# A change to a kernel

A Trainium2 kernel in raw Bass. Each change is traced through the code before it is run; then its result is given, and at the end why.

## The inputs

From the reference program:

~~~python
D_MODEL = 2048
BATCH = 1
SEQ = 256
DEPTH = 1
CHUNK = 64
HG_HEADS = 8
HG_DK = 128
HG_DV = 128
HG_WIDTH = HG_HEADS * HG_DV
AT_HEADS = 16
AT_DH = 64
AT_WIDTH = AT_HEADS * AT_DH
LEFT_CHUNKS = 8
BAND = (LEFT_CHUNKS + 1) * CHUNK
REL_CLIP = 256
N_REL = 2 * REL_CLIP + 1
D_FF = 4 * D_MODEL
N_BRANCH = 2
EPS = 1e-6
D_IN = 4 * HG_WIDTH + 3 * AT_WIDTH + N_BRANCH * D_MODEL
SPLIT_POINTS = (HG_WIDTH, 2 * HG_WIDTH, 3 * HG_WIDTH, 4 * HG_WIDTH,
                4 * HG_WIDTH + AT_WIDTH, 4 * HG_WIDTH + 2 * AT_WIDTH, 4 * HG_WIDTH + 3 * AT_WIDTH)
N_META = 16
GRID_W = 64
Q_BLOCK = 128
HEAD_DIM = 128
MIX_WIDTH = D_MODEL
A_WIDTH = MIX_WIDTH // 2
A_HEADS = A_WIDTH // HEAD_DIM
A_KV_HEADS = 2
A_GROUP = A_HEADS // A_KV_HEADS
B_WIDTH = MIX_WIDTH - A_WIDTH
B_V_DIM = HEAD_DIM
B_QK_DIM = HEAD_DIM // 2
B_HEADS = B_WIDTH // B_V_DIM
ROPE_THETA = 10000.0
NORM_EPS = 1e-6
A_Q_COLS = A_HEADS * HEAD_DIM
A_KV_COLS = A_KV_HEADS * HEAD_DIM
A_GATE_COLS = A_WIDTH
def setup_inputs(seed=0):
    out = dict(first_inputs(seed))
    for name, value in second_inputs(seed + 1).items():
        if name != "x":
            out[name + "_2"] = value
    return out
def setup_inputs(seed=0):
    import zlib
    import numpy as np
    out = dict(_drawn_inputs(seed))
    spreads = {}
    factors = {'hg_norm_w': 6.973,
     'rel_bias': 6.157,
     'norm_mix_w': 4.584,
     'norm_mlp_w': 2.704,
     'q_norm_g_2': 8.0,
     'k_norm_g_2': 8.0,
     'lambda_q1_2': 3.106,
     'subln_g_2': 4.403,
     'post_norm_g_2': 3.845}
    for name, (base, spread) in spreads.items():
        noise = np.random.default_rng([zlib.crc32(name.encode()), seed]).standard_normal(out[name].shape)
        drawn = base * np.exp(spread * noise) if base else spread * noise
        out[name] = __import__('jax').numpy.asarray(drawn.astype(out[name].dtype))
    for name, factor in factors.items():
        out[name] = (out[name] * factor).astype(out[name].dtype)
    return out
~~~

## The kernel

This version passes the check below. Parts that the changes do not touch are left out, as marked.

~~~python
import math
from contextlib import ExitStack
import numpy as np
import concourse.bass as bass
from concourse import mybir
ACT = mybir.ActivationFunctionType
ALU = mybir.AluOpType
AX = mybir.AxisListType
F32 = mybir.dt.float32
F32R = mybir.dt.float32r
P = 128
D = 2048
T = 256
NT = T // P
META = 16
TM = T + META
KT = D // P
HG = 8
AH = 16
DH = 64
N_REL = 513
REL_CLIP = 256
H2 = 8
# ... lines 24 to 26 left out
CW = 512
CK = 2
NC = KT // CK
SLOTS = 4
LEAD = 4
C_IN = 0
G_IN = 22
C_BR = C_IN + G_IN * NC
C_OUT = C_BR + 4 * NC
C_FF = C_OUT + 4 * NC
QUARTERS = 4
C_IN2 = C_FF + QUARTERS * 8 * NC
# ... lines 39 to 42 left out
SETS_BEFORE_2 = (G_IN + 8 + 4 + 32) // 2
# ... lines 44 to 48 left out
B_UNITS = H2 * NT
UNITS = 2 * B_UNITS
# ... lines 51 to 57 stand in the diff
    if 0 <= pos < B_UNITS:
        return pos
# ... lines 60 to 62 left out
def program(nc, x, w_in, lb_logits, hg_norm_w, rel_bias, w_branch_a, w_branch_b, w_out, norm_mix_w,
# ... lines 64 to 66 left out
    with ExitStack() as ctx:
        def sb(name, shape, dt=F32):
            return ctx.enter_context(nc.sbuf_tensor(name, shape, dt))
        def sem(name):
            return ctx.enter_context(nc.semaphore(name))
        raw = sb("raw", [P, SLOTS, CK, CW])
        whi = sb("whi", [P, SLOTS, CK, CW], F32R)
        wlo = sb("wlo", [P, SLOTS, CK, CW], F32R)
        xhi = sb("xhi", [P, KT, TM], F32R)
        xlo = sb("xlo", [P, KT, TM], F32R)
        ident = sb("ident", [P, P])
        ones = sb("ones", [P, P])
# ... lines 79 to 84 stand in the diff
        gvec = sb("gvec", [P, 4])
        subg = sb("subg", [P, 1])
        lamv = sb("lamv", [P, 4, DH])
        lams = sb("lams", [P, 8])
        eps_t = sb("eps_t", [P, 1])
        ss = sb("ss", [P, 16])
        sq = sb("sq", [P, 3, NT, 4])
        rstd = sb("rstd", [P, 16])
# ... lines 93 to 99 left out
        ps = ctx.enter_context(nc.psum_tensor("ps", [P, 8, 512], F32))
        def at(name, kib, shape, dt=F32):
            with ExitStack() as tmp:
                if kib:
                    tmp.enter_context(nc.sbuf_tensor(name + "_pad", [P, int(kib * 256)], F32))
                return tmp.enter_context(nc.sbuf_tensor(name, shape, dt))
        x_nat = at("x_nat", 32, [P, NT, D])
        meta_nat = at("meta_nat", 80, [META, D])
        junk = at("junk", 72, [P, D])
# ... lines 109 to 114 stand in the diff
        aq = at("aq", 32, [P, HG, T])
        ak = at("ak", 40, [P, HG, T])
        av = at("av", 48, [P, NT, AH * DH])
# ... lines 118 to 135 left out
        prob_t = at("prob_t", 112.5, [P, 2, 3 * P])
        part_a = at("part_a", 88, [P, 4, T])
# ... lines 138 to 143 stand in the diff
        fin_w = at("fin_w", 80, [P, D])
        kb = at("kb", 0, [P, H2, TM])
        qb = at("qb", 8.5, [P, H2, T])
        v_nat = at("v_nat", 17, [P, 10, NT, P])
# ... lines 148 to 156 stand in the diff
        qg = at("qg", 96, [P, 4, TM])
        qsq = at("qsq", 100.25, [P, 4, TM])
        qrot = at("qrot", 104.5, [P, 4, TM])
        p2 = at("p2", 108.75, [P, 4, 2, TM])
        ob2 = at("ob2", 0, [P, H2, T])
# ... lines 162 to 171 left out
        pe_done = sem("pe_done")
        set_free = [sem(f"set_free{i}") for i in range(2)]
        kvb_free = sem("kvb_free")
        x_in = [sem("x_in0"), sem("x_in1")]
        ident_in, mixw_in, c_in, meta_in = [sem(n) for n in ("ident_in", "mixw_in", "c_in", "meta_in")]
        mask_in, h_in, finw_in, postw_in = [sem(n) for n in ("mask_in", "h_in", "finw_in", "postw_in")]
        rel_in = [sem("rel_in0"), sem("rel_in1")]
        rel_ready = sem("rel_ready")
        n_ss, n_sum, n_sd, n_rs, n_un0, n_un1, n_tr, n_hi = [sem(n) for n in (
# ... lines 181 to 186 stand in the diff
        m_ss, m_sd, m_un, m_tr, m_hi, meta_ready, m_w = [sem(n) for n in ("m_ss", "m_sd", "m_un", "m_tr", "m_hi", "meta_ready", "m_w")]
        e_sig = sem("e_sig")
        dve_step = sem("dve_step")
        sp_turn = sem("sp_turn")
        hg_s, hg_m, hg_acc, hg_q, hg_k, hg_g = [sem(n) for n in ("hg_s", "hg_m", "hg_acc", "hg_q", "hg_k", "hg_g")]
        hg_o, hg_os, hg_o2, hg_ss, hg_sd, hg_rs, hg_t, hg_y, hg_hi, ya_ready = [sem(n) for n in (
# ... lines 193 to 198 left out
        nr_ev, nr_ss, nr_sd, nr_rs, nr_rot, nr_sin, nr_cos, nr_done = [sem(n) for n in (
            "nr_ev", "nr_ss", "nr_sd", "nr_rs", "nr_rot", "nr_sin", "nr_cos", "nr_done")]
# ... lines 201 to 211 left out
        def pset(s):
            return ps[:, 2 * s:2 * s + 2, :].rearrange("p b (x c) -> p (b x) c", x=2)
        misc = ps[:, 4:8, :]
        def spread(a, *dims):
            return bass.AP(a.tensor, a.offset, [list(a.ap[0])] + [list(d) for d in dims])
        def row_all(w, n):
            return bass.AP(w.tensor, w.offset, [[0, P], [1, n]])
        def set_needs():
            n = [SETS_BEFORE_2 + 3] * 2
            need = {}
            for j in range(5, G_IN2):
                s = (j - 5) % 2
                need[j] = n[s]
                n[s] += 1
                if j == 5:
# ... lines 227 to 232 stand in the diff
            def chunk(c0, k, src):
                if not isinstance(c0, int) or c0 + k >= SLOTS:
                    sp.wait_ge(wlo_ready, c0 + k - SLOTS + 1)
                    sp.sem_inc(sp_turn, 1)
                sp.dma_start(raw[:, k % SLOTS], src).then_inc(raw_in[k % SLOTS], 16)
            def rows(w, k, cols):
                return w[:, CK * k:CK * k + CK, cols]
# ... lines 240 to 276 left out
        def _(pe):
            mm = nc.tensor.matmul
            def chunk_t(c0, k, kt0, xh, xl, outs, n, first, last, shared=True):
                pe.wait_ge(wlo_ready, c0 + k + 1)
                for j in range(CK):
                    kt = kt0 + j
                    for b in range(4):
                        cols = slice(b * P, (b + 1) * P)
                        for i, (w, v) in enumerate(((whi, xh), (whi, xl), (wlo, xh))):
                            start = first and j == 0 and i == 0 and (b % 2 == 0 or not shared)
                            ins = mm(outs[b], w[:, k % SLOTS, j, cols], v[:, kt, 0:n], start=start,
                                     stop=last and j == CK - 1 and i == 2, skip_group_check=True)
                ins.then_inc(pe_done, 1)
            def chunk_n(c0, k, kt0, xh, xl, s, first, last):
                pe.wait_ge(wlo_ready, c0 + k + 1)
                for j in range(CK):
                    kt = kt0 + j
                    for t in range(NT):
                        toks = slice(t * P, (t + 1) * P)
                        for i, (v, w) in enumerate(((xh, whi), (xh, wlo), (xl, whi))):
                            ins = mm(ps[:, 2 * s + t, :], v[:, kt, toks], w[:, k % SLOTS, j, :],
                                     start=first and j == 0 and i == 0,
                                     stop=last and j == CK - 1 and i == 2, skip_group_check=True)
# ... lines 300 to 312 stand in the diff
                                                  normed[:, t, kt * P:(kt + 1) * P], ident[:])
                    if kt % 2 == 1:
                        ins.then_inc(n_tr, 1)
            def turn_meta():
                pe.wait_ge(m_un, 1)
                for kt in range(KT):
                    ins = nc.tensor.transpose(ps[:, 3, kt * META:(kt + 1) * META],
# ... lines 320 to 326 stand in the diff
                    pe.wait_ge(hg_q, level)
                if level > 1:
                    pe.wait_ge(hg_k, level - 1)
                if level < LEVELS - 1:
                    for i in range(HG * NT):
                        hd, toks = i // NT, slice((i % NT) * P, (i % NT + 1) * P)
                        ins = mm(misc[:, i // 4, (i % 4) * P:(i % 4 + 1) * P], kr[:, hd, toks],
                                 qp[:, hd, toks], start=True, stop=True)
                else:
                    for hd in range(HG):
                        ins = mm(misc[:, hd // 4, (hd % 4) * P:(hd % 4 + 1) * P], kr[:, hd, 0:P],
# ... lines 338 to 415 left out
            with pe.Fori(0, 4) as n:
                c0 = C_BR + NC * n
                for s, (yh, yl) in enumerate(((ya_hi, ya_lo), (yb_hi, yb_lo))):
                    pe.wait_ge(set_free[s], G_IN // 2 + n)
                    if s == 1:
# ... lines 421 to 451 stand in the diff
                else:
                    pe.wait_ge(vt_c[b % 2], (b - 4) // 2 + 1)
                o = ps[:, 4 + b % 4, :]
                nc.tensor.transpose(o[:, 0:P], v_t[:, b, 0:P], ident[:])
                nc.tensor.transpose(o[:, P:T], v_t[:, b, P:T], ident[:])
                nc.tensor.transpose(o[0:META, T:T + P], v_t[:, b, T:TM], ident[:]).then_inc(vt_t[b % 2], 1)
            def rope_squares(n, s):
                pe.wait_ge(nr_ev, 2 * n + 1)
                if n == 0:
                    pe.wait_ge(set_free[0], SETS_BEFORE_2 + 3)
                    pe.wait_ge(set_free[1], SETS_BEFORE_2 + 3)
                for i in range(2):
                    src = qsq[:, i, :] if n == 0 else qsq[:, 2 * i:2 * i + 2, 0:T]
                    w = TM if n == 0 else 2 * T
                    ins = mm(ps[:, 2 * s + i, 0:w], ones[:], src, start=True, stop=True)
# ... lines 467 to 472 stand in the diff
                    ins = mm(ps[:, 2 * s + i, 0:w], turn[:], src, start=True, stop=True)
                ins.then_inc(nr_rot, 1)
            def scores(u):
                hd, t = divmod(u % B_UNITS, NT)
# ... lines 477 to 532 left out
            pe.wait_ge(c_in, 16 * N_CONST)
            for j in range(G_IN2):
                c0 = C_IN2 + NC * j
                kv = j < 5
                if kv and j % 2 == 0:
                    for s in range(2):
# ... lines 539 to 544 stand in the diff
                else:
                    s = (j - 5) % 2
                    pe.wait_ge(set_free[s], need2[j])
# ... lines 548 to 553 stand in the diff
                        values_turn(2 * (k - 1))
                        values_turn(2 * (k - 1) + 1)
                    for n, jn in enumerate((5, 8, 9)):
                        if j == jn and k == 1:
                            rope_squares(n, (1, 0, 1)[n])
                        if j == jn and k == 4:
# ... lines 560 to 565 stand in the diff
                    for k in range(NC):
                        mixer = 1 if k < NC // 2 else 0
                        pe.wait_ge((ya2_ready, yb2_ready)[mixer], 1 + k % (NC // 2) // 2)
                        chunk_n(C_OUT2 + 2 * NC * i + NC * s, k, CK * (k % (NC // 2)), yt_hi[mixer], yt_lo[mixer],
                                s, k == 0, k == NC - 1)
        @block.scalar
        def _(act):
            f = nc.scalar.activation
            def split_hi(c0, k):
                act.wait_ge(raw_in[k % SLOTS], 4 * c0 + 16 * (k // SLOTS + 1))
                if not isinstance(c0, int) or c0 + k >= SLOTS:
                    act.wait_ge(pe_done, c0 + k - SLOTS + 1)
# ... lines 578 to 592 stand in the diff
                act.wait_ge(x_in[t], 16)
                for i in range(4):
                    cols = slice(i * CW, (i + 1) * CW)
# ... lines 596 to 602 stand in the diff
                act.wait_ge(meta_in, 16)
                act.wait_ge(n_hi, KT)
                f(junk[0:META, :], meta_nat[:], ACT.Square, accum_out=ss[0:META, 8:9]).then_inc(m_ss, 1)
                act.wait_ge(m_ss, 1)
                f(ss[0:META, 8:9], ss[0:META, 8:9], ACT.Sqrt, bias=eps_t[0:META], scale=1.0 / D).then_inc(m_sd, 1)
# ... lines 608 to 611 left out
            def sigmoid(dst, s, done):
                f(dst, pset(s), ACT.Sigmoid).then_inc(done, 1)
# ... lines 614 to 682 left out
            with act.Fori(0, 4) as n:
                for k in range(NC):
# ... lines 685 to 705 stand in the diff
                    dst = (ya_hi, yb_hi)[g // 2]
                    f(dst[:, 4 * (g % 2):4 * (g % 2) + 4, :], relu2[:], ACT.Copy).then_inc(up_hi, 1)
# ... lines 708 to 751 stand in the diff
                f(v_meta[:, b, :], ps[0:META, 4 + b % 4, T:T + P], ACT.Copy).then_inc(vt_c[1], 1)
            def rope_root(n, s):
                act.wait_ge(nr_ss, n + 1)
                if n == 0:
                    dst, src = qsq[:, 0:2, :], ps[:, 2 * s:2 * s + 2, 0:TM]
                else:
                    dst, src = qsq[:, :, 0:T], pset(s)
# ... lines 759 to 775 left out
            def side(pos):
# ... lines 777 to 780 left out
                if POS_BN < pos <= POS_BN + 4:
                    i = pos - POS_BN - 1
                    act.wait_ge(bn_ss, i + 1)
                    f(obr[:, 2 * i:2 * i + 2, :], ps[:, 4 + i, :].rearrange("p (x c) -> p x c", x=2), ACT.Sqrt,
                      bias=eps_t[:], scale=1.0 / P).then_inc(bn_sd, 1)
            def y_upper(mixer, i, src, ready, done):
                act.wait_ge(ready, i + 1)
                f(yt_hi[mixer][:, 4 * i:4 * i + 4, :], src[:, 4 * i:4 * i + 4, :], ACT.Copy).then_inc(done, 1)
# ... lines 789 to 794 stand in the diff
                        if j == jn and k == 2:
                            rope_root(n, (1, 0, 1)[n])
# ... lines 797 to 817 left out
        def _(dve):
            tt, ts, stt = nc.vector.tensor_tensor, nc.vector.tensor_scalar, nc.vector.scalar_tensor_tensor
            steps = [0]
            def own(ins):
                steps[0] += 1
                ins.then_inc(dve_step, 1)
                dve.wait_ge(dve_step, steps[0])
# ... lines 825 to 841 stand in the diff
            nc.vector.memset(eps_t[:], EPS).then_inc(setup, 1)
# ... lines 843 to 849 stand in the diff
                dve.wait_ge(c_in, 16 * N_CONST)
                own(tt(lbs[:, 0], lbt[:, 0], lbt[:, 1], ALU.max))
                own(tt(lbt[:, 0], lbt[:, 0], lbs[:, 0], ALU.subtract))
                tt(lbt[:, 1], lbt[:, 1], lbs[:, 0], ALU.subtract).then_inc(lb_max, 1)
# ... lines 854 to 859 stand in the diff
                own(nc.vector.reciprocal(rstd[0:META, 8:9], ss[0:META, 8:9]))
                ts(meta_nat[:], meta_nat[:], rstd[0:META, 8:9], None, ALU.mult).then_inc(m_un, 1)
                dve.wait_ge(lb_exp, 1)
                own(tt(lbs[:, 1], lbe[:, 0], lbe[:, 1], ALU.add))
# ... lines 864 to 981 left out
            with dve.Fori(0, 4) as n:
                c0 = C_BR + NC * n
# ... lines 984 to 986 left out
                tt(part_a[:], pset(0), gates[:, bass.ds(4 * n, 4), :], ALU.mult).then_inc(set_free[0], 1)
                for k in range(4, 8):
                    split_lo(c0, LEAD + k)
                dve.wait_ge(pe_done, c0 + 8)
                tt(part_b[:], pset(1), gates[:, bass.ds(4 * n + 16, 4), :], ALU.mult).then_inc(set_free[1], 1)
                dve.wait_ge(br_hi, n + 1)
# ... lines 993 to 1014 stand in the diff
                    tt(dl[:, bs, :], relu2[:], dh[:, bs, :], ALU.subtract).then_inc(up_ready, 1)
# ... lines 1016 to 1043 stand in the diff
                nc.vector.tensor_copy(v_meta[:, b, :], ps[0:META, 4 + b % 4, T:T + P]).then_inc(vt_c[0], 1)
            def rope_inverse(n, i):
                dve.wait_ge(nr_sd, n + 1)
                v = qsq[:, i:i + 1, :] if n == 0 else qsq[:, 2 * i:2 * i + 2, 0:T]
                nc.vector.reciprocal(v, v).then_inc(nr_rs, 1)
            def rope_sin(n, s):
                dve.wait_ge(nr_rot, n + 1)
                if n == 0:
                    tt(qrot[:, 0:2, :], ps[:, 2 * s:2 * s + 2, 0:TM], spread(sin_t[:], [0, 2], [1, TM]),
# ... lines 1053 to 1065 stand in the diff
                hd, t = divmod(u % B_UNITS, NT)
                dve.wait_ge(u_s, u + 1)
# ... lines 1068 to 1094 left out
            def side(pos):
# ... lines 1096 to 1101 left out
                if POS_BN + 1 < pos <= POS_BN + 5:
                    i = pos - POS_BN - 2
                    dve.wait_ge(bn_sd, i + 1)
                    nc.vector.reciprocal(obr[:, 2 * i:2 * i + 2, :], obr[:, 2 * i:2 * i + 2, :]).then_inc(bn_rs, 1)
            def y_lower(mixer, i, src, upper, ready):
                dve.wait_ge(upper, i + 1)
                tt(yt_lo[mixer][:, 4 * i:4 * i + 4, :], src[:, 4 * i:4 * i + 4, :],
                   yt_hi[mixer][:, 4 * i:4 * i + 4, :], ALU.subtract).then_inc(ready, 1)
# ... lines 1110 to 1118 stand in the diff
                    for n, jn in enumerate((5, 8, 9)):
                        if j == jn and k in (3, 4):
# ... lines 1121 to 1151 left out
        def _(pool):
# ... lines 1153 to 1156 left out
            small = [
# ... lines 1158 to 1160 left out
                (gvec[:, 1:2], q_norm_g_2[0].rearrange("(p k) -> p k", k=1)),
                (gvec[:, 2:3], k_norm_g_2[0].rearrange("(p k) -> p k", k=1)),
                (gvec[:, 3:4], subln_g_2[0].rearrange("(p k) -> p k", k=1)),
                (lamv[:, 0], row_all(lambda_q1_2, DH)), (lamv[:, 1], row_all(lambda_k1_2, DH)),
# ... lines 1165 to 1170 stand in the diff
            assert len(small) == N_CONST
            load(meta_nat[:], meta_tokens_2).then_inc(meta_in, 16)
            for dst, src in small:
                load(dst, src).then_inc(c_in, 16)
            load(masks[:], level_masks).then_inc(mask_in, 16)
            def level_add(level, i):
                pool.wait_ge(hg_m, 2 * level + i + 1)
                half = slice(8 * i, 8 * i + 8)
# ... lines 1179 to 1224 left out
            with pool.Fori(0, 4) as n:
                pool.wait_ge(set_free[1], G_IN // 2 + n + 1)
                tt(both[:], part_a[:], part_b[:], ALU.add).then_inc(br_m, 1)
            pool.wait_ge(br_ready, 4)
            load(fin_w[:], row_all(norm_final_w, D)).then_inc(finw_in, 16)
            with pool.Fori(0, QUARTERS) as q:
# ... lines 1231 to 1236 stand in the diff
                nb = 2 if n == 0 else 4
                dst = ka[:] if n == 0 else qa[:, 4 * (n - 1):4 * n, :]
                v, r, q = qg[:, 0:nb, 0:w], qrot[:, 0:nb, 0:w], qsq[:, 0:nb, 0:w]
                tt(v, v, spread(cos_t[:], [0, nb], [1, w]), ALU.mult).then_inc(nr_cos, 1)
# ... lines 1241 to 1281 left out
    col = np.concatenate([np.arange(T) % 64, np.zeros(META, int)]).astype(f32)
    ang = np.stack([row[:, None] * inv_freq, col[:, None] * inv_freq]).astype(f32)
    half = np.concatenate([ang[0], ang[0], ang[1], ang[1]], axis=1).T
# ... lines 1285 to 1309 left out
~~~

## The check

Each version is built for the chip and then run in the instruction-level simulator with its race detector on. The run must end, and the outputs must be finite and agree with the reference within bounds. A version can fail by a data race, a semaphore race, a deadlock, NaN or inf, wrong values, a read of memory that it has not written, or a refusal by the build. The simulator fills memory that was never written with NaN and refuses most reads of bytes that still belong to an earlier tile.

## Change 1, to the kernel above

~~~diff
--- before.py
+++ after.py
@@ -51,7 +51,7 @@
 POS_BN = 23
 POS_A = 28
 LAMBDA_INIT = 0.8 - 0.6 * math.exp(-0.3 * 0)
-N_CONST = 16
+N_CONST = 17
 E_STEP = {g: n for n, g in enumerate([0, 1, 2, 3, 6, 7])}
 N_E1 = len(E_STEP)
 def unit_at(pos):
@@ -79,6 +79,7 @@
         mix_w = sb("mix_w", [P, KT])
         mlp_w = sb("mlp_w", [P, KT])
         pre_w = sb("pre_w", [P, KT])
+        fin_k = sb("fin_k", [P, KT])
         lbt = sb("lbt", [P, 2, HG])
         lbe = sb("lbe", [P, 2, HG])
         lbs = sb("lbs", [P, 4, HG])
@@ -109,6 +110,7 @@
         junk_b = at("junk_b", 108, [P, D])
         junk3 = at("junk3", 56, [P, D])
         junk3_b = at("junk3_b", 64, [P, D])
+        junk_out = at("junk_out", 100, [P, D])
         meta_t = at("meta_t", 88, [P, KT, META])
         qp = at("qp", 16, [P, HG, T])
         v_hg = at("v_hg", 24, [P, NT, HG * P])
@@ -138,6 +140,8 @@
         part_b = at("part_b", 92, [P, 4, T])
         both = at("both", 96, [P, 4, T])
         h = at("h", 32, [P, NT, D])
+        x2hi = at("x2hi", 48, [P, KT, T], F32R)
+        x2lo = at("x2lo", 64, [P, KT, T], F32R)
         normed = at("normed", 56, [P, NT, D])
         relu = at("relu", 88, [P, 4, T])
         relu2 = at("relu2", 96, [P, 4, T])
@@ -148,9 +152,11 @@
         v_meta = at("v_meta", 27, [META, 10, P])
         ka = at("ka", 48, [P, KV2, TM])
         qa = at("qa", 51, [P, H2, T])
-        v_t = at("v_t", 60, [P, 10, TM])
-        oa = at("oa", 60, [P, H2, T])
-        ob = at("ob", 68, [P, H2, T])
+        row_s = at("row_s", 59, [P, TM])
+        diag = at("diag", 76.5, [P, NT, P])
+        v_t = at("v_t", 60.25, [P, 10, TM])
+        oa = at("oa", 60.0625, [P, H2, T])
+        ob = at("ob", 68.0625, [P, H2, T])
         pt2 = at("pt2", 76.5, [P, 2, 3 * P])
         ga = at("ga", 80, [P, H2, T])
         gb = at("gb", 88, [P, H2, T])
@@ -181,6 +187,7 @@
             "n_ss", "n_sum", "n_sd", "n_rs", "n_un0", "n_un1", "n_tr", "n_hi")]
         x_ready = sem("x_ready")
         f_w, f_sq, f_un = sem("f_w"), sem("f_sq"), sem("f_un")
+        r_diag, r_mm, r_ready, nr_raw, g_raw = [sem(n) for n in ("r_diag", "r_mm", "r_ready", "nr_raw", "g_raw")]
         h_ready = sem("h_ready")
         setup = sem("setup")
         lb_max, lb_exp, lam_sum, lam_exp = [sem(n) for n in ("lb_max", "lb_exp", "lam_sum", "lam_exp")]
@@ -227,6 +234,11 @@
                     n[1] += 1
             return need, n
         need2, sets_before_out2 = set_needs()
+        out_free = [G_IN // 2 + 4 + n // 2 + 1 for n in range(4)]
+        down_free = [G_IN // 2 + 8 + 4 * (QUARTERS - 1) + g // 2 + 1 for g in range(4)]
+        def turned(n, i):
+            o = (i % 2) * T
+            return ps[:, 4 + 2 * (n % 2) + i // 2, o:o + T]
         block = ctx.enter_context(nc.Block())
         @block.sync
         def _(sp):
@@ -300,13 +312,24 @@
                 ins.then_inc(pe_done, 1)
             def blocks(s):
                 return [pset(s)[:, b, :] for b in range(4)]
-            def turn_normed(b):
+            def turn_group(b, n, freed):
+                pe.wait_ge(set_free[n % 2], freed)
+                if n >= 2:
+                    pe.wait_ge(x_ready, KT * b + 4 * n - 4)
+                for i in range(4):
+                    kt = 4 * n + i
+                    for t in range(NT):
+                        ins = nc.tensor.transpose(turned(n, i)[:, t * P:(t + 1) * P],
+                                                  h[:, t, kt * P:(kt + 1) * P], ident[:])
+                    if i % 2 == 1:
+                        ins.then_inc(n_tr, 1)
+            def turn_normed():
                 for kt in range(KT):
                     if kt % 4 == 0:
-                        pe.wait_ge(n_un0, 4 * b + kt // 4 + 1)
-                        pe.wait_ge(n_un1, 4 * b + kt // 4 + 1)
+                        pe.wait_ge(n_un0, kt // 4 + 1)
+                        pe.wait_ge(n_un1, kt // 4 + 1)
                     if kt >= 8 and kt % 2 == 0:
-                        pe.wait_ge(x_ready, KT * b + kt - 6)
+                        pe.wait_ge(x_ready, kt - 6)
                     for t in range(NT):
                         o = (kt % 2) * T + t * P
                         ins = nc.tensor.transpose(ps[:, 4 + (kt % 8) // 2, o:o + P],
@@ -320,7 +343,7 @@
                                               meta_nat[:, kt * P:(kt + 1) * P], ident[0:META, 0:META])
                 ins.then_inc(m_tr, 1)
             pe.wait_ge(ident_in, 16)
-            turn_normed(0)
+            turn_normed()
             def level_scores(level):
                 pe.wait_ge(hg_m, 2 * level) if level else None
                 if level:
@@ -421,31 +444,36 @@
                         pe.wait_ge(at_y, AH // 2)
                     for k in range(NC // 2):
                         chunk_t(c0, NC // 2 * s + k, CK * k, yh, yl, blocks(s), T, k == 0, k == NC // 2 - 1)
-            with pe.Fori(0, 2) as i:
-                for s in range(2):
-                    pe.wait_ge(set_free[s], G_IN // 2 + 4 + i)
-                    for k in range(NC):
+            for n in range(4):
+                pe.wait_ge(set_free[n % 2], G_IN // 2 + 4 + n // 2)
+                for k in range(NC):
+                    if n == 0:
                         pe.wait_ge(br_ready, k // 2 + 1)
-                        chunk_n(C_OUT + 2 * NC * i + NC * s, k, CK * k, xhi, xlo, s, k == 0, k == NC - 1)
-            turn_normed(1)
-            def quarter(q):
+                    if n >= 1 and k == 2:
+                        turn_group(1, n - 1, out_free[n - 1])
+                    chunk_n(C_OUT + NC * n, k, CK * k, xhi, xlo, n % 2, k == 0, k == NC - 1)
+            def quarter(q, first=False, last=False):
                 c0 = C_FF + 8 * NC * q
                 for g in range(4):
                     pe.wait_ge(set_free[g % 2], G_IN // 2 + 6 + 4 * q + g // 2)
                     for k in range(NC):
-                        if g == 0:
+                        if first and g == 0:
+                            if k == 2:
+                                turn_group(1, 3, out_free[3])
                             pe.wait_ge(x_ready, KT + CK * (k + 1))
-                        chunk_t(c0 + NC * g, k, CK * k, xhi, xlo, blocks(g % 2), T, k == 0, k == NC - 1)
+                        chunk_t(c0 + NC * g, k, CK * k, x2hi, x2lo, blocks(g % 2), T, k == 0, k == NC - 1)
                 for g in range(4):
                     pe.wait_ge(set_free[g % 2], G_IN // 2 + 8 + 4 * q + g // 2)
                     for k in range(NC):
                         pe.wait_ge(up_ready, 4 * q + k // 2 + 1)
                         uh, ul = (ya_hi, ya_lo) if k < NC // 2 else (yb_hi, yb_lo)
+                        if last and g >= 1 and k == 2:
+                            turn_group(2, g - 1, down_free[g - 1])
                         chunk_n(c0 + 4 * NC + NC * g, k, CK * (k % (NC // 2)), uh, ul, g % 2, k == 0, k == NC - 1)
-            with pe.Fori(0, QUARTERS - 1) as q:
+            quarter(0, first=True)
+            with pe.Fori(1, QUARTERS - 1) as q:
                 quarter(q)
-            quarter(QUARTERS - 1)
-            turn_normed(2)
+            quarter(QUARTERS - 1, last=True)
             def values_turn(b):
                 if b < 4:
                     pe.wait_ge(kvb_free, 2)
@@ -467,6 +495,7 @@
                 ins.then_inc(nr_ss, 1)
             def rope_turn_halves(n, s):
                 pe.wait_ge(nr_sd, n + 1)
+                pe.wait_ge(nr_ev, 2 * n + 2)
                 for i in range(2):
                     src = qg[:, i, :] if n == 0 else qg[:, 2 * i:2 * i + 2, 0:T]
                     w = TM if n == 0 else 2 * T
@@ -539,6 +568,8 @@
                         pe.wait_ge(set_free[s], SETS_BEFORE_2 + j // 2)
                     outs = [ps[:, b, 0:TM] for b in range(4)]
                 elif kv:
+                    if j == 1:
+                        pe.wait_ge(r_ready, 1)
                     if j == 3:
                         pe.wait_ge(kvb_free, 1)
                     outs = [ps[:, 4 + b, 0:TM] for b in range(4)]
@@ -548,6 +579,8 @@
                     outs = blocks(s)
                 for k in range(NC):
                     if j == 0:
+                        if k == 2:
+                            turn_group(2, 3, down_free[3])
                         pe.wait_ge(x_ready, 2 * KT + CK * (k + 1))
                     chunk_t(c0, k, CK * k, xhi, xlo, outs, TM if kv else T, k == 0, k == NC - 1, shared=not kv)
                     if j == 5 and 1 <= k <= 5:
@@ -560,6 +593,11 @@
                             rope_turn_halves(n, (1, 0, 1)[n])
                     if j >= J_B:
                         side(NC * (j - J_B) + k)
+                if j == 0:
+                    pe.wait_ge(r_diag, NT)
+                    for t in range(NT):
+                        ins = mm(ps[:, 4, t * P:(t + 1) * P], ones[:], diag[:, t, :], start=True, stop=True)
+                    ins.then_inc(r_mm, 1)
             with pe.Fori(0, 2) as i:
                 for s in range(2):
                     pe.wait_ge(set_free[s], sets_before_out2[s] + i)
@@ -578,15 +616,22 @@
                 f(whi[:, k % SLOTS], raw[:, k % SLOTS], ACT.Copy).then_inc(whi_ready, 1)
             def square(part, n, src, junk_, t, done):
                 f(junk_, src, ACT.Square, accum_out=sq[:, part, t, n:n + 1]).then_inc(done, 1)
-            def norm(b, src, w, col):
+            def row_root(b, col):
                 act.wait_ge(n_sum, b + 1)
                 f(ss[:, col:col + 2], ss[:, col:col + 2], ACT.Sqrt, bias=eps_t[:], scale=1.0 / D).then_inc(n_sd, 1)
-                act.wait_ge(n_rs, b + 1)
+            def turned_upper(b, n, dst, w):
+                for i in range(4):
+                    kt = 4 * n + i
+                    act.wait_ge(n_tr, KT // 2 * b + kt // 2 + 1)
+                    f(dst[:, kt, 0:T], turned(n, i), ACT.Copy, scale=w[:, kt:kt + 1]).then_inc(n_hi, 1)
+            def norm(src, w):
+                row_root(0, 0)
+                act.wait_ge(n_rs, 1)
                 for i in range(4):
                     cols = slice(i * CW, (i + 1) * CW)
-                    f(normed[:, 1, cols], src[:, 1, cols], ACT.Copy, scale=rstd[:, col + 1:col + 2]).then_inc(n_un1, 1)
+                    f(normed[:, 1, cols], src[:, 1, cols], ACT.Copy, scale=rstd[:, 1:2]).then_inc(n_un1, 1)
                 for kt in range(KT):
-                    act.wait_ge(n_tr, KT // 2 * b + kt // 2 + 1)
+                    act.wait_ge(n_tr, kt // 2 + 1)
                     f(xhi[:, kt, 0:T], ps[:, 4 + (kt % 8) // 2, (kt % 2) * T:(kt % 2) * T + T], ACT.Copy,
                       scale=w[:, kt:kt + 1]).then_inc(n_hi, 1)
             for t in range(NT):
@@ -596,7 +641,7 @@
                     square(0, i, x_nat[:, t, cols], junk[:, cols] if t == 0 else junk_b[:, cols], t, n_ss)
             act.wait_ge(setup, 1)
             act.wait_ge(mixw_in, 16)
-            norm(0, x_nat, mix_w, 0)
+            norm(x_nat, mix_w)
             for k in range(LEAD):
                 split_hi(C_IN, k)
             def start_meta():
@@ -685,21 +730,35 @@
                     split_hi(C_BR + NC * n, LEAD + k)
                 act.wait_ge(br_m, n + 1)
                 f(xhi[:, bass.ds(4 * n, 4), 0:T], both[:], ACT.Copy).then_inc(br_hi, 1)
-            def h_squares(part, n, free, done):
+            def h_squares(n, free, done, into):
                 act.wait_ge(set_free[n % 2], free)
                 for t in range(NT):
                     cols = slice(n * CW, (n + 1) * CW)
-                    square(part, n, h[:, t, cols], (junk, junk_b)[t][:, cols], t, done)
+                    square(1, n, h[:, t, cols], (into, junk_b)[t][:, cols], t, done)
+            def scaled_squares(n):
+                act.wait_ge(f_w, n + 1)
+                for t in range(NT):
+                    cols = slice(n * CW, (n + 1) * CW)
+                    square(2, n, h[:, t, cols], (junk3, junk3_b)[t][:, cols], t, n_ss)
             for n in range(4):
                 for k in range(NC):
                     split_hi(C_OUT + NC * n, LEAD + k)
-                h_squares(1, n, G_IN // 2 + 4 + n // 2 + 1, n_ss)
-            norm(1, h, mlp_w, 2)
-            def quarter(q, last):
+                    if n >= 1 and k == 0:
+                        h_squares(n - 1, out_free[n - 1], n_ss, junk_out)
+                    if n >= 1 and k == 1:
+                        turned_upper(1, n - 1, x2hi, mlp_w)
+            def quarter(q, first=False, last=False):
                 c0 = C_FF + 8 * NC * q
                 for g in range(4):
                     for k in range(NC):
                         split_hi(c0 + NC * g, LEAD + k)
+                        if first and g == 0:
+                            if k == 0:
+                                h_squares(3, out_free[3], n_ss, junk_out)
+                            if k == 1:
+                                turned_upper(1, 3, x2hi, mlp_w)
+                            if k == 5:
+                                row_root(1, 2)
                     act.wait_ge(pe_done, c0 + NC * (g + 1))
                     f(relu[:], pset(g % 2), ACT.Relu).then_inc(set_free[g % 2], 1)
                     act.wait_ge(up_sq, 4 * q + g + 1)
@@ -708,44 +767,34 @@
                 for g in range(4):
                     for k in range(NC):
                         split_hi(c0 + 4 * NC + NC * g, LEAD + k)
-                    if last:
-                        h_squares(1, g, G_IN // 2 + 8 + 4 * q + g // 2 + 1, f_sq)
-                        act.wait_ge(f_w, g + 1)
-                        for t in range(NT):
-                            cols = slice(g * CW, (g + 1) * CW)
-                            square(2, g, h[:, t, cols], (junk3, junk3_b)[t][:, cols], t, n_ss)
-            with act.Fori(0, QUARTERS - 1) as q:
-                quarter(q, False)
-            quarter(QUARTERS - 1, True)
-            act.wait_ge(f_un, 1)
-            f(ss[:, 4:6], ss[:, 4:6], ACT.Sqrt, bias=eps_t[:], scale=1.0 / D).then_inc(f_un, 1)
-            norm(2, h, pre_w, 6)
+                        if last and g >= 1:
+                            if k == 0:
+                                h_squares(g - 1, down_free[g - 1], f_sq, junk)
+                            if k == 1:
+                                turned_upper(2, g - 1, xhi, fin_k)
+                            if k == 4:
+                                scaled_squares(g - 1)
+            quarter(0, first=True)
+            with act.Fori(1, QUARTERS - 1) as q:
+                quarter(q)
+            quarter(QUARTERS - 1, last=True)
             def evac_in2(j):
-                act.wait_ge(pe_done, C_IN2 + NC * (j + 1))
-                if j in (0, 2):
-                    for s in range(2):
-                        dst = kb if j == 0 else v_t
-                        f(dst[:, (0 if j == 0 else 0) + 2 * s:2 * s + 2, :], ps[:, 2 * s:2 * s + 2, 0:TM],
-                          ACT.Copy).then_inc(set_free[s], 1)
-                elif j in (1, 3):
-                    dst = kb if j == 1 else v_t
-                    f(dst[:, 4:8, :], ps[:, 4:8, 0:TM], ACT.Copy).then_inc(kvb_free, 1)
-                elif j == 4:
-                    f(qg[:, 0:2, :], ps[:, 0:2, 0:TM], ACT.Copy, scale=gvec[:, 2:3]).then_inc(nr_ev, 1)
-                    f(qsq[:, 0:2, :], ps[:, 0:2, 0:TM], ACT.Square).then_inc(set_free[0], 1)
-                    f(v_t[:, 8:10, :], ps[:, 2:4, 0:TM], ACT.Copy).then_inc(set_free[1], 1)
-                elif j in (5, 6):
-                    s = (j - 5) % 2
-                    f(qb[:, 4 * s:4 * s + 4, :], pset(s), ACT.Copy, scale=DH ** -0.5).then_inc(set_free[s], 1)
+                if j == 4:
+                    act.wait_ge(set_free[0], SETS_BEFORE_2 + 3)
+                    f(qsq[:, 0:2, :], qg[:, 0:2, :], ACT.Square).then_inc(nr_ev, 1)
+                    act.wait_ge(nr_ev, 1)
+                    f(qg[:, 0:2, :], qg[:, 0:2, :], ACT.Copy, scale=gvec[:, 2:3]).then_inc(nr_ev, 1)
                 elif j in (7, 8):
                     n = j - 6
-                    act.wait_ge(nr_done, n)
-                    f(qg[:, :, 0:T], pset(n - 1), ACT.Copy, scale=gvec[:, 1:2]).then_inc(nr_ev, 1)
-                    f(qsq[:, :, 0:T], pset(n - 1), ACT.Square).then_inc(nr_ev, 1)
-                else:
-                    g = (j - 9)
+                    act.wait_ge(nr_raw, n)
+                    f(qsq[:, :, 0:T], qg[:, :, 0:T], ACT.Square).then_inc(nr_ev, 1)
+                    act.wait_ge(nr_ev, 2 * n + 1)
+                    f(qg[:, :, 0:T], qg[:, :, 0:T], ACT.Copy, scale=gvec[:, 1:2]).then_inc(nr_ev, 1)
+                elif j >= 9:
+                    g = j - 9
                     dst = gb if g < 2 else ga
-                    sigmoid(dst[:, 4 * (g % 2):4 * (g % 2) + 4, :], g % 2, e_sig)
+                    act.wait_ge(g_raw, g + 1)
+                    f(pset(g % 2), dst[:, 4 * (g % 2):4 * (g % 2) + 4, :], ACT.Sigmoid).then_inc(e_sig, 1)
             def values_copy(b):
                 act.wait_ge(vt_t[1], b // 2 + 1)
                 f(v_nat[:, b, :, :], ps[:, 4 + b % 4, 0:T].rearrange("p (t c) -> p t c", t=2), ACT.Copy)
@@ -789,6 +838,18 @@
             for j in range(G_IN2):
                 for k in range(NC):
                     split_hi(C_IN2 + NC * j, LEAD + k)
+                    if j == 0:
+                        if k == 0:
+                            h_squares(3, down_free[3], f_sq, junk)
+                        if k == 1:
+                            turned_upper(2, 3, xhi, fin_k)
+                        if k == 2:
+                            scaled_squares(3)
+                        if k == 3:
+                            act.wait_ge(f_un, 1)
+                            f(ss[:, 4:6], ss[:, 4:6], ACT.Sqrt, bias=eps_t[:], scale=1.0 / D).then_inc(f_un, 1)
+                        if k == 4:
+                            row_root(2, 6)
                     if j == 5 and 2 <= k <= 6:
                         values_copy(2 * (k - 2) + 1)
                     for n, jn in enumerate((5, 8, 9)):
@@ -825,17 +886,21 @@
             def split_lo(c0, k):
                 dve.wait_ge(whi_ready, c0 + k + 1)
                 tt(wlo[:, k % SLOTS], raw[:, k % SLOTS], whi[:, k % SLOTS], ALU.subtract).then_inc(wlo_ready, 1)
-            def norm(b, src, w, col):
-                dve.wait_ge(n_sd, b + 1)
-                nc.vector.reciprocal(rstd[:, col:col + 2], ss[:, col:col + 2]).then_inc(n_rs, 1)
-                norm_tail(b, src, w, col)
-            def norm_tail(b, src, w, col):
-                dve.wait_ge(n_rs, b + 1)
+            def turned_lower(b, n, dst, hi, w):
+                for i in range(4):
+                    kt = 4 * n + i
+                    dve.wait_ge(n_hi, KT * b + kt + 1)
+                    stt(out=dst[:, kt, 0:T], in0=turned(n, i), scalar=w[:, kt:kt + 1], in1=hi[:, kt, 0:T],
+                        op0=ALU.mult, op1=ALU.subtract).then_inc(x_ready, 1)
+            def norm(src, w):
+                dve.wait_ge(n_sd, 1)
+                nc.vector.reciprocal(rstd[:, 0:2], ss[:, 0:2]).then_inc(n_rs, 1)
+                dve.wait_ge(n_rs, 1)
                 for i in range(4):
                     cols = slice(i * CW, (i + 1) * CW)
-                    ts(normed[:, 0, cols], src[:, 0, cols], rstd[:, col:col + 1], None, ALU.mult).then_inc(n_un0, 1)
+                    ts(normed[:, 0, cols], src[:, 0, cols], rstd[:, 0:1], None, ALU.mult).then_inc(n_un0, 1)
                 for kt in range(KT):
-                    dve.wait_ge(n_hi, KT * b + kt // 2 * 2 + 2)
+                    dve.wait_ge(n_hi, kt // 2 * 2 + 2)
                     stt(out=xlo[:, kt, 0:T], in0=ps[:, 4 + (kt % 8) // 2, (kt % 2) * T:(kt % 2) * T + T],
                         scalar=w[:, kt:kt + 1], in1=xhi[:, kt, 0:T], op0=ALU.mult,
                         op1=ALU.subtract).then_inc(x_ready, 1)
@@ -843,7 +908,7 @@
             own(nc.vector.memset(ones[:], 1.0))
             dve.wait_ge(n_ss, 8)
             nc.vector.tensor_reduce(ss[:, 0:2], sq[:, 0], AX.X, ALU.add).then_inc(n_sum, 1)
-            norm(0, x_nat, mix_w, 0)
+            norm(x_nat, mix_w)
             for k in range(LEAD):
                 split_lo(C_IN, k)
             def start_small():
@@ -854,6 +919,7 @@
                 own(tt(lamv[:, 0], lamv[:, 0], lamv[:, 1], ALU.mult))
                 own(tt(lamv[:, 2], lamv[:, 2], lamv[:, 3], ALU.mult))
                 nc.vector.tensor_reduce(lams[:, 0:2], lamv[:, 0:4:2, :], AX.X, ALU.add).then_inc(lam_sum, 1)
+                own(tt(fin_k[:], fin_k[:], pre_w[:], ALU.mult))
                 own(ts(subg[:], gvec[:, 3:4], 1.0 - LAMBDA_INIT, None, ALU.mult))
             def start_meta():
                 dve.wait_ge(m_sd, 1)
@@ -993,22 +1059,30 @@
                 tt(xlo[:, bass.ds(4 * n, 4), 0:T], both[:], xhi[:, bass.ds(4 * n, 4), 0:T],
                    ALU.subtract).then_inc(br_ready, 1)
             dve.wait_ge(h_in, 16)
-            with dve.Fori(0, 2) as i:
-                for s in range(2):
-                    c0 = C_OUT + 2 * NC * i + NC * s
-                    for k in range(NC):
-                        split_lo(c0, LEAD + k)
-                    dve.wait_ge(pe_done, c0 + NC)
-                    hv = h[:, :, bass.ds(2 * CW * i + CW * s, CW)]
-                    tt(hv, hv, ps[:, 2 * s:2 * s + 2, :], ALU.add).then_inc(set_free[s], 1)
-            dve.wait_ge(n_ss, 16)
-            nc.vector.tensor_reduce(ss[:, 2:4], sq[:, 1], AX.X, ALU.add).then_inc(n_sum, 1)
-            norm(1, h, mlp_w, 2)
-            def quarter(q, last):
+            for n in range(4):
+                c0, s = C_OUT + NC * n, n % 2
+                for k in range(NC):
+                    split_lo(c0, LEAD + k)
+                    if n >= 1 and k == 1:
+                        turned_lower(1, n - 1, x2lo, x2hi, mlp_w)
+                dve.wait_ge(pe_done, c0 + NC)
+                hv = h[:, :, n * CW:(n + 1) * CW]
+                tt(hv, hv, ps[:, 2 * s:2 * s + 2, :], ALU.add).then_inc(set_free[s], 1)
+            def quarter(q, first=False, last=False):
                 c0 = C_FF + 8 * NC * q
                 for g in range(4):
                     for k in range(NC):
                         split_lo(c0 + NC * g, LEAD + k)
+                        if first and g == 0:
+                            if k == 1:
+                                turned_lower(1, 3, x2lo, x2hi, mlp_w)
+                            if k == 4:
+                                dve.wait_ge(n_ss, 16)
+                                nc.vector.tensor_reduce(ss[:, 2:4], sq[:, 1], AX.X, ALU.add).then_inc(n_sum, 1)
+                            if k == 6:
+                                dve.wait_ge(n_sd, 2)
+                                own(nc.vector.reciprocal(rstd[:, 2:4], ss[:, 2:4]))
+                                own(tt(rstd[:, 14:16], rstd[:, 2:4], rstd[:, 2:4], ALU.mult))
                     dve.wait_ge(up_hi, 4 * q + g + 1)
                     dh, dl = ((ya_hi, ya_lo), (yb_hi, yb_lo))[g // 2]
                     bs = slice(4 * (g % 2), 4 * (g % 2) + 4)
@@ -1016,28 +1090,40 @@
                 for g in range(4):
                     for k in range(NC):
                         split_lo(c0 + 4 * NC + NC * g, LEAD + k)
+                        if last and g >= 1 and k == 1:
+                            turned_lower(2, g - 1, xlo, xhi, fin_k)
                     dve.wait_ge(pe_done, c0 + 4 * NC + NC * (g + 1))
-                    hv = h[:, :, g * CW:(g + 1) * CW]
-                    tt(hv, hv, ps[:, 2 * (g % 2):2 * (g % 2) + 2, :], ALU.add).then_inc(set_free[g % 2], 1)
-                    if last:
-                        if g == 0:
-                            dve.wait_ge(finw_in, 16)
-                        dve.wait_ge(f_sq, 2 * (g + 1))
-                        tt(hv, hv, spread(fin_w[:, g * CW:(g + 1) * CW], [0, NT], [1, CW]), ALU.mult).then_inc(f_w, 1)
-            with dve.Fori(0, QUARTERS - 1) as q:
-                quarter(q, False)
-            quarter(QUARTERS - 1, True)
-            nc.vector.tensor_reduce(ss[:, 4:6], sq[:, 1], AX.X, ALU.add).then_inc(f_un, 1)
-            dve.wait_ge(n_ss, 24)
-            own(nc.vector.tensor_reduce(ss[:, 6:8], sq[:, 2], AX.X, ALU.add))
-            dve.wait_ge(f_un, 2)
-            own(nc.vector.reciprocal(rstd[:, 4:6], ss[:, 4:6]))
-            own(tt(ss[:, 6:8], ss[:, 6:8], rstd[:, 4:6], ALU.mult))
-            tt(ss[:, 6:8], ss[:, 6:8], rstd[:, 4:6], ALU.mult).then_inc(n_sum, 1)
-            dve.wait_ge(n_sd, 3)
-            own(nc.vector.reciprocal(rstd[:, 12:14], ss[:, 6:8]))
-            tt(rstd[:, 6:8], rstd[:, 12:14], rstd[:, 4:6], ALU.mult).then_inc(n_rs, 1)
-            norm_tail(2, h, pre_w, 6)
+                    for t in range(NT):
+                        hv = h[:, t, g * CW:(g + 1) * CW]
+                        ins = stt(out=hv, in0=ps[:, 2 * (g % 2) + t, :], scalar=rstd[:, 14 + t:15 + t], in1=hv,
+                                  op0=ALU.mult, op1=ALU.add)
+                    ins.then_inc(set_free[g % 2], 1)
+            quarter(0, first=True)
+            with dve.Fori(1, QUARTERS - 1) as q:
+                quarter(q)
+            quarter(QUARTERS - 1, last=True)
+            def row_scales(k):
+                if k == 3:
+                    dve.wait_ge(f_sq, 8)
+                    nc.vector.tensor_reduce(ss[:, 4:6], sq[:, 1], AX.X, ALU.add).then_inc(f_un, 1)
+                    dve.wait_ge(n_ss, 24)
+                    own(nc.vector.tensor_reduce(ss[:, 6:8], sq[:, 2], AX.X, ALU.add))
+                if k == 4:
+                    dve.wait_ge(f_un, 2)
+                    own(nc.vector.reciprocal(rstd[:, 4:6], ss[:, 4:6]))
+                    own(tt(ss[:, 6:8], ss[:, 6:8], rstd[:, 4:6], ALU.mult))
+                    tt(ss[:, 6:8], ss[:, 6:8], rstd[:, 4:6], ALU.mult).then_inc(n_sum, 1)
+                if k == 5:
+                    dve.wait_ge(n_sd, 3)
+                    own(nc.vector.reciprocal(rstd[:, 12:14], ss[:, 6:8]))
+                    own(tt(rstd[:, 6:8], rstd[:, 12:14], rstd[:, 4:6], ALU.mult))
+                    for t in range(NT):
+                        ts(diag[:, t, :], ident[:], rstd[:, 6 + t:7 + t], None, ALU.mult).then_inc(r_diag, 1)
+                if k == 6:
+                    dve.wait_ge(r_mm, 1)
+                    own(nc.vector.memset(row_s[:, T:TM], 1.0))
+                    own(nc.vector.tensor_copy(row_s[:, 0:T], ps[:, 4, 0:T]))
+                    dve.sem_inc(r_ready, 1)
             def values_copy(b):
                 dve.wait_ge(vt_t[0], b // 2 + 1)
                 nc.vector.tensor_copy(v_nat[:, b, :, :], ps[:, 4 + b % 4, 0:T].rearrange("p (t c) -> p t c", t=2))
@@ -1053,13 +1139,37 @@
                        ALU.mult).then_inc(set_free[s], 1)
                 else:
                     tt(qrot[:, :, 0:T], pset(s), spread(sin_t[:], [0, 4], [1, T]), ALU.mult).then_inc(set_free[s], 1)
+            def rows(n, w):
+                return spread(row_s[:], [0, n], [1, w])
             def evac_in2(j):
-                if j < 9:
+                dve.wait_ge(pe_done, C_IN2 + NC * (j + 1))
+                if j in (0, 2):
+                    for s in range(2):
+                        dst = (kb if j == 0 else v_t)[:, 2 * s:2 * s + 2, :]
+                        tt(dst, ps[:, 2 * s:2 * s + 2, 0:TM], rows(2, TM), ALU.mult).then_inc(set_free[s], 1)
+                    return
+                if j in (1, 3):
+                    dst = (kb if j == 1 else v_t)[:, 4:8, :]
+                    tt(dst, ps[:, 4:8, 0:TM], rows(4, TM), ALU.mult).then_inc(kvb_free, 1)
+                    return
+                if j == 4:
+                    tt(qg[:, 0:2, :], ps[:, 0:2, 0:TM], rows(2, TM), ALU.mult).then_inc(set_free[0], 1)
+                    tt(v_t[:, 8:10, :], ps[:, 2:4, 0:TM], rows(2, TM), ALU.mult).then_inc(set_free[1], 1)
+                    return
+                if j in (5, 6):
+                    s = (j - 5) % 2
+                    stt(out=qb[:, 4 * s:4 * s + 4, :], in0=pset(s), scalar=DH ** -0.5, in1=rows(4, T), op0=ALU.mult,
+                        op1=ALU.mult).then_inc(set_free[s], 1)
+                    return
+                if j in (7, 8):
+                    dve.wait_ge(nr_done, j - 6)
+                    tt(qg[:, :, 0:T], pset(j - 7), rows(4, T), ALU.mult).then_inc(nr_raw, 1)
                     return
                 g = j - 9
                 s, half = g % 2, slice(4 * (g % 2), 4 * (g % 2) + 4)
+                dst = (gb if g < 2 else ga)[:, half, :]
+                tt(dst, pset(s), rows(4, T), ALU.mult).then_inc(g_raw, 1)
                 dve.wait_ge(e_sig, N_E1 + g + 1)
-                dst = (gb if g < 2 else ga)[:, half, :]
                 stt(out=dst, in0=pset(s), scalar=subg[:] if g < 2 else 1.0, in1=dst, op0=ALU.mult,
                     op1=ALU.mult).then_inc(set_free[s], 1)
             def unit_max(u):
@@ -1110,9 +1220,10 @@
             for j in range(G_IN2):
                 for k in range(NC):
                     split_lo(C_IN2 + NC * j, LEAD + k)
-                    if j == 0 and k in (2, 4):
+                    if j == 0:
+                        row_scales(k)
+                    if j == 1 and k in (2, 4):
                         t = k // 2 - 1
-                        dve.wait_ge(n_un1, 12)
                         ts(h[:, t], h[:, t], rstd[:, 4 + t:5 + t], None, ALU.mult).then_inc(h_ready, 1)
                     if j == 5 and 2 <= k <= 6:
                         values_copy(2 * (k - 2))
@@ -1165,6 +1276,7 @@
                 (lamv[:, 2], row_all(lambda_q2_2, DH)), (lamv[:, 3], row_all(lambda_k2_2, DH)),
                 (mlp_w[:], norm_mlp_w[0].rearrange("(k p) -> p k", p=P)),
                 (pre_w[:], pre_norm_g_2[0].rearrange("(k p) -> p k", p=P)),
+                (fin_k[:], norm_final_w.rearrange("(k p) -> p k", p=P)),
                 (cos_t[:], rope_cos), (sin_t[:], rope_sin), (turn[:], rope_turn),
                 (dist[:], distance.rearrange("(t p) k -> p t k", p=P)),
             ]
@@ -1231,6 +1343,12 @@
                 for g in range(4):
                     pool.wait_ge(set_free[g % 2], G_IN // 2 + 6 + 4 * q + g // 2 + 1)
                     tt(relu2[:], relu[:], relu[:], ALU.mult).then_inc(up_sq, 1)
+            pool.wait_ge(finw_in, 16)
+            for g in range(4):
+                hv = h[:, :, g * CW:(g + 1) * CW]
+                pool.wait_ge(f_sq, 2 * (g + 1))
+                pool.wait_ge(n_tr, KT + 2 * (g + 1))
+                tt(hv, hv, spread(fin_w[:, g * CW:(g + 1) * CW], [0, NT], [1, CW]), ALU.mult).then_inc(f_w, 1)
             def rope(n):
                 pool.wait_ge(nr_rot, n + 1)
                 w = TM if n == 0 else T
~~~

### Trace

**Step 1, the hunks in order.**
- `N_CONST` goes from 16 to 17. A `fin_k` tile is added.
- New placed tiles: `junk_out` at 100, `x2hi` at 48, `x2lo` at 64, `row_s` at 59, `diag` at 76.5. `v_t`, `oa` and `ob` are shifted.
- New semaphores: `r_diag, r_mm, r_ready, nr_raw, g_raw`.
- New helpers: `out_free`, `down_free`, `turned(n, i)` over banks 4 to 7.
- PE: `turn_group`, a one-shot `turn_normed()`, an unrolled output loop, `quarter(first, last)`, a row broadcast into bank 4, and waits on `r_ready` and `nr_ev`.
- ACT: `row_root`, `turned_upper`, `h_squares` with a junk argument, `scaled_squares`, a changed `evac_in2`, and calls at j == 0.
- DVE: `turned_lower`, the `fin_k` product, the rstd² fold, `row_scales`, row-scaled evacuations, and the h scaling moved to j == 1.
- Pool: one more constant, and the `fin_w` product over h.

**Step 2, constants.** The list grows by one `(fin_k[:], ...)`, and `assert len(small) == N_CONST` grows with it. `own(tt(fin_k[:], fin_k[:], pre_w[:], ALU.mult))` follows the `c_in` wait. This closes.

**Step 3, places in SBUF.**
- h takes 32 to 48 KiB, x2hi 48 to 64 and x2lo 64 to 80. `junk` (72 to 80) would hit x2lo, so the early squares use `junk_out` (100 to 108).
- In the last quarter `junk` and `junk3` reuse x2lo and x2hi. `h_squares(g - 1, ...)` first waits for down group 0, whose matmuls follow every up matmul on PE, and matmuls complete in program order.
- row_s is 272*4 = 1088 bytes, 59 to 60.0625, which meets oa exactly. v_t is 60.25 to 70.875 and diag 76.5 to 77.5.
- diag overlaps `junk` group 2. DVE passes `f_sq` 8 before writing diag. row_s overlaps `junk3`, and DVE passes `n_ss` 24 first.
- The tiles of left-out lines 118 to 135 cannot be placed.

**Step 4, output groups.** Take n = 1. PE does chunks 0 and 1, then `turn_group(1, 0, out_free[0])` with out_free[0] = 11+4+0+1 = 16, given by the DVE addition of group 0. ACT at k == 0 squares the group, and at k == 1 it waits for `n_tr`. DVE at k == 1 waits for `n_hi`. The splits for chunks 2 to 5 are already issued on both engines, so PE is not starved.
For group 2, PE waits `x_ready` 16+8-4 = 20, met by `turned_lower(1, 0)` (16 to 20). For group 3 it waits 24, met by group 1. Group 3 is turned in quarter 0, g == 0, k == 2, with ACT and DVE calls at k == 1. The count ends at 32, and PE's last up wait is 16+16 = 32. It closes.

**Step 5, bank sharing in `turned_lower`.** Does DVE read a bank while ACT reads it? `turned(n, 0)` and `turned(n, 1)` are halves of one bank. DVE waits `n_hi, KT * b + kt + 1`, so at i = 0 it may read bank 4 while ACT reads the other half for i = 1. The older wait was `kt // 2 * 2 + 2`, past both halves. The Trainium skill's page "PSUM — Partial Sum Buffer" counts ScalarE and VectorE reads of one bank and quadrant at once as a collision. This stays open as a possible fault; whether the race detector counts two reads is not shown.

**Step 6, feed-forward algebra.** rstd² is written in `rstd[:, 14:16]` at quarter 0, g 0, k 6, before the first down evacuation. relu squared is quadratic in the row scale, so `stt(... scalar=rstd[:, 14 + t:15 + t] ...)` is right. The operand has one PSUM tensor and one SBUF tensor, which is legal.

**Step 7, Pool product.** It waits `f_sq` 2(g+1) and `n_tr` 16+2(g+1). `n_tr` is 8 after the first norm and 16 after b = 1, so 18, 20, 22 and 24 follow the transposes of each h group. f_w then frees `scaled_squares`. Consistent.

**Step 8, the third turn (b = 2), counted on all three engines.**
- PE: `if last and g >= 1 and k == 2: turn_group(2, g - 1, ...)` gives groups 0, 1, 2. At j == 0, k == 2, `turn_group(2, 3, down_free[3])` gives group 3.
- ACT: `turned_upper(2, g - 1, xhi, fin_k)` gives 0, 1, 2. At j == 0, k == 1, `turned_upper(2, 3, xhi, fin_k)` gives 3.
- DVE: `if last and g >= 1 and k == 1: turned_lower(2, g - 1, xlo, xhi, fin_k)` gives 0, 1, 2.

Where is DVE's group 3? The j == 0 body is `split_lo(...)` then `row_scales(k)`, and `row_scales` has branches for k == 3, 4, 5 and 6 only, none of which calls `turned_lower`. The loop's other j == 0 text is gone. No printed line calls `turned_lower(2, 3, ...)`.

**Step 9, what follows from it.** `x_ready` stands at 32 after b = 1. Groups 0 to 2 add 12, giving 44. PE at j == 0 waits `2 * KT + CK * (k + 1)`:
- k = 0: 34.
- k = 2: 38, and `turn_group(2, 3)` wants 32+12-4 = 40. Both are met.
- k = 5: 44, met.
- k = 6: 46, not met.

Could another increment supply it? The printed increments of `x_ready` are those in `norm` (16) and `turned_lower`. Branch operands use `br_ready` and meta uses `meta_ready`, and the passing code reached exactly 48 from three norms. PE therefore stops at chunk 6. ACT's `split_hi(C_IN2, LEAD + 6)` waits `pe_done` C_IN2 + 7 and stops. DVE at k = 6 waits for a `whi_ready` that never comes. No engine can move.

**Step 10, the rest of projection 2.** `nr_ev` gives 1 and 2 for n = 0 and 3 and 4 for n = 1, matching `2 * n + 1` and `2 * n + 2`. `set_free[0]` reaches 33+3 at j == 4 as ACT wants. The r_mm block lies after the k loop of j == 0 on PE, while DVE waits `r_mm` at k == 6, before its remaining k == 7 split. PE needs chunks 0 to 7 of j == 0, whose splits have a lead of four, so that wait alone is harmless. The gate sigmoid writes fp32 to PSUM from SBUF, which is legal.

**Step 11, weighing.** The missing lower turn of group 3 stops PE on every schedule, at 44 against 46. The half-bank read overlap comes earlier but is only possible, and depends on reads counting against reads. The forecast is a hang in the first weight group of the second input projection.

Verdict before the run: it deadlocks (chance of passing: 2 in 100).

### Result

The version failed with a data race.

~~~text
PsumBankConflict: PSUM bank conflict (core 0): DVE READ(ps) and the earlier Activation READ(ps) both use PSUM bank 4, partitions 0-31, and nothing orders them: the earlier instruction is Activation instruction #354 and engine DVE is only synchronized with Activation instructions through #353.
Prior Instruction I-14315 : ACT Activation wait:S[n_tr]>=9 out=[dt.float32r@x2hi_set+256:[[4096, 128], [1, 256]]] in=[dt.float32@ps_set+2304:[[4096, 128], [1, 256]], 0, dt.float32@mlp_w_set+1:[[16, 128], [1, 1]], 0] func=ActivationFunctionType.Copy  update:S[n_hi]++1
Current Instruction I-16855 : DVE TensorScalarPtr wait:S[n_hi]>=17 out=[dt.float32r@x2lo_set:[[4096, 128], [1, 256]]] in=[dt.float32@ps_set+2048:[[4096, 128], [1, 256]], dt.float32@mlp_w_set:[[16, 128], [1, 1]], dt.float32r@x2hi_set:[[4096, 128], [1, 256]]] op0=AluOpType.mult reverse0=False op1=AluOpType.subtract reverse1=False apply_transpose=False is_tensor_scalar_addr=False is_scalar_tensor_tensor=True is_tensor_tensor_scan=False negate_second_output=False  update:S[x_ready]++1
~~~

## Trying a fix

Step 5 named this fault: DVE's wait `n_hi` >= 17 reaches Activation #353, while #354, at `ps_set+2304`, still reads bank 4. `turned_lower` must wait for the bank's pair, as `norm` does. Steps 8 and 9 found the missing `turned_lower(2, 3, ...)`, added at chunk 1.

~~~diff
--- before.py
+++ after.py
@@ -890,5 +890,5 @@
                 for i in range(4):
                     kt = 4 * n + i
-                    dve.wait_ge(n_hi, KT * b + kt + 1)
+                    dve.wait_ge(n_hi, KT * b + kt // 2 * 2 + 2)
                     stt(out=dst[:, kt, 0:T], in0=turned(n, i), scalar=w[:, kt:kt + 1], in1=hi[:, kt, 0:T],
                         op0=ALU.mult, op1=ALU.subtract).then_inc(x_ready, 1)
@@ -1222,4 +1222,6 @@
                     split_lo(C_IN2 + NC * j, LEAD + k)
                     if j == 0:
+                        if k == 1:
+                            turned_lower(2, 3, xlo, xhi, fin_k)
                         row_scales(k)
                     if j == 1 and k in (2, 4):
~~~

The pair count orders both ACT reads of a bank before DVE's first, and `turned_upper` never waits on DVE within a group, so no cycle arises. The added call brings `x_ready` from 44 to 48 with splits up to chunk 5 already issued, enough for PE to turn group 3 at chunk 2. The counts close; the main risk is a hidden overlap of the moved tiles with those of left-out lines, or an ordering fault in the new evacuations. Chance of passing: 77 in 100.

The patched version passed the check.

The run confirms that both hunks together pass; neither was run alone, so the hang on paper at `x_ready` 44 was never seen, and the patched version was not run on a chip. The wait cures the race by ordering both ACT reads of a bank before DVE's first. It gives up DVE's start on the first half while ACT reads the second. The added call completes the change, and no printed line shows another place to mend.

## Why change 1 failed

The rule comes from the Trainium skill's PSUM page: ScalarE and VectorE may not read one bank and quadrant at the same time, disjoint columns included, so what has to be ordered is the bank and not the address. In the kernel before the change, DVE's `norm_tail` rounded its `n_hi` wait up to the pair of tiles in a bank, and that protected these reads.

A chip would be exposed too: the same page reports that such reads raise `PSUM_COLLISION` and mostly return wrong data when they overlap in time.

The trace in hindsight. Step 5 found the exact wait, bank and rule, then left it as "a possible fault; whether the race detector counts two reads is not shown", and step 11 ranked it as "only possible". The page cited in step 5 says that reads against reads collide, and the check fails on accesses that nothing orders. The place is met at the first `turned_lower(1, 0, ...)`, in output group n = 1, long before the second input projection.

Steps 8 and 9 hold on recount: the missing call is a second fault on paper, which the failing run never reached.

To carry over. When a per-tile wait replaces one rounded up to a pair, check whether the pair shares a PSUM bank and quadrant: ScalarE's read of the other half must then be ordered with VectorE's read too, before it or after it. Rank two accesses from different engines to one bank and quadrant that nothing orders as a certain finding, at the place where they are first met.
